# A change to a kernel

A Trainium2 kernel in raw Bass. Each change is traced through the code before it is run; then its result is given, and at the end why.

## The inputs

From the reference program:

~~~python
D_MODEL = 2048
BATCH = 1
SEQ = 256
DEPTH = 2
HEAD_DIM = 128
EPS = 1e-6
DN_QK_HEADS = 8
DN_V_HEADS = 16
DN_DK = 128
DN_DV = 128
DN_CONV = 4
DN_CHUNK = 64
SW_HEADS = 8
SW_PATTERNS = ((128, 1), (512, 4), (2048, 16))
SW_GROUPS = 3
SW_BLOCK = 128
ROPE_THETA = 500000.0
ROPE_DIM = HEAD_DIM // 4
SC_WIDTH = 3072
SC_CONV = 3
A_Q = DN_QK_HEADS * DN_DK
A_K = DN_QK_HEADS * DN_DK
A_V = DN_V_HEADS * DN_DV
A_Z = A_V
B_Q = SW_GROUPS * SW_HEADS * HEAD_DIM
B_K = SW_HEADS * HEAD_DIM
B_V = SW_HEADS * HEAD_DIM
B_Z = B_V
HYB_IN = A_Q + A_K + A_V + A_Z + 2 * DN_V_HEADS + B_Q + B_K + B_V + B_Z
HYB_MIX = A_V + B_V
N_EVEN = (DEPTH + 1) // 2
N_ODD = DEPTH // 2
DEPTH_2 = 1
SSM_WIDTH = D_MODEL // 2
SSM_GROUP = 16
SSM_GROUPS = SSM_WIDTH // SSM_GROUP
SSM_STATE = 64
DT_MIN = 0.001
DT_MAX = 0.1
ATTN_HEADS = 8
ATTN_WIDTH = ATTN_HEADS * HEAD_DIM
MOBA_BLOCK = 256
MOBA_TOPK = 3
Q_BLOCK = 128
REL_BUCKETS = 32
REL_MAX_DIST = 128
D_FF = 4 * D_MODEL
N_MOD = 6
NEG_INF = -1e30
def setup_inputs(seed=0):
    out = dict(first_inputs(seed))
    for name, value in second_inputs(seed + 1).items():
        if name != "x":
            out[name + "_2"] = value
    return out
def setup_inputs(seed=0):
    import zlib
    import numpy as np
    out = dict(_drawn_inputs(seed))
    spreads = {}
    factors = {'rel_bias_2': 3.609,
     'norm_mix_g_2': 8.0,
     'ssm_a_re_2': 64.0,
     'ssm_a_im_2': 64.0,
     'ssm_log_dt_2': 64.0,
     'ssm_b_re_2': 64.0,
     'ssm_b_im_2': 64.0,
     'ssm_c_re_2': 64.0,
     'ssm_c_im_2': 64.0,
     'w_glu_2': 2.712,
     'b_glu_2': 61.92,
     'norm_mlp_g_2': 6.132,
     'norm_final_g_2': 7.811}
    for name, (base, spread) in spreads.items():
        noise = np.random.default_rng([zlib.crc32(name.encode()), seed]).standard_normal(out[name].shape)
        drawn = base * np.exp(spread * noise) if base else spread * noise
        out[name] = __import__('jax').numpy.asarray(drawn.astype(out[name].dtype))
    for name, factor in factors.items():
        out[name] = (out[name] * factor).astype(out[name].dtype)
    return out
~~~

## The kernel

This version passes the check below. Parts that the changes do not touch are left out, as marked.

~~~python
import math
import numpy as np
import concourse.bass as bass
from concourse import mybir
P = 128
T = 256
D = 2048
KC = D // P
EPS = 1e-6
NEG = -1e30
F32 = mybir.dt.float32
F32R = mybir.dt.float32r
# ... lines 13 to 16 left out
V_HEADS = 16
# ... lines 18 to 50 left out
HYB_CONST_WIDTHS = [
# ... lines 52 to 63 left out
HYC, HYC_N = offsets(HYB_CONST_WIDTHS)
# ... lines 65 to 69 left out
def program(nc, stack, ins, out_d):
    base0 = 16512
    top = [base0]
# ... lines 73 to 86 left out
    xs = place("xs", [P, KC, 2 * T], F32R)
# ... lines 88 to 99 left out
    arena = top[0]
    hid2 = nc.alloc_sbuf_tensor_at("hid2", [P, 32, 2 * T], F32R, offset=hid_at)
    arena2 = hid_at + 32 * 2 * T * 4
    x_at = 229344 - KC * T * 4
    x_at -= x_at % 32
    x = nc.alloc_sbuf_tensor_at("x", [P, KC, T], F32, offset=x_at)
    xacc = nc.alloc_sbuf_tensor_at("xacc", [P, KC, T], F32, offset=xs_at)
    def V(name, a=0, n=None):
        at, w = VEC[name]
        n = w - a if n is None else n
        if isinstance(a, int):
            return vec[:, at + a:at + a + n]
        return vec[:, bass.ds(at + a, n)]
    def C(name):
        at, w = CST[name]
        return cst[:, at:at + w]
    ident, upper, ones = C("ident"), C("upper"), C("ones")
    top[0] = arena + 32768
    nsq0 = place("nsq0", [P, 4, T])
    nyb0 = place("nyb0", [P, 4, T])
    assert top[0] <= x_at
    top[0] = arena
    hyc = place("hyc", [P, HYC_N])
    def H(name):
        at, w = HYC[name]
        return hyc[:, at:at + w]
    cb = place("cb", [P, 4, 4 + T])
    qkv = place("qkv", [P, 4, T])
    th = place("th", [P, 4, T])
    sqq = th
    zz = place("zz", [P, 2, T])
    zs = place("zs", [P, 2, T])
    gA = place("gA", [P, 4, P])
    gB = place("gB", [P, 4, P])
    eg = place("eg", [P, 2, P])
# ... lines 135 to 140 stand in the diff
    Xm = place("Xm", [P, 4, 64])
    vn0 = place("vn0", [P, 2, P])
    wTn = place("wTn", [P, 2, P])
# ... lines 144 to 147 left out
    gcum = place("gcum", [P, V_HEADS, 2])
    gnat = place("gnat", [P, V_HEADS, 2])
    ngcum = place("ngcum", [P, V_HEADS, 2])
    beta = place("beta", [P, V_HEADS, 2])
    bhalf = place("bhalf", [P, V_HEADS, 2])
    bexp = place("bexp", [P, V_HEADS, 2])
    kdecf = place("kdecf", [P, V_HEADS, 2])
    gt = place("gt", [P, 6, 2 * V_HEADS])
# ... lines 156 to 161 left out
    bzs = place("bzs", [P, T])
    bth = place("bth", [P, T])
    yb = place("yb", [P, T])
# ... lines 165 to 173 stand in the diff
    top[0] = arena
    cc = place("cc", [P, 4, T])
    uu = place("uu", [P, 4, T])
# ... lines 177 to 179 left out
    sc_end = top[0]
    top[0] = x_at - 4 * (4 * SLAB + 512)
    ada_at = top[0]
    araw = place("araw", [P, ADA_RING, SLAB])
    aacc = place("aacc", [P, 512])
    assert sc_end <= ada_at and top[0] <= x_at
    top[0] = arena2
    norm_g = place("norm_g", [P, KC])
# ... lines 188 to 196 left out
    top[0] = second
# ... lines 198 to 208 left out
    top[0] = hid_at
# ... lines 210 to 216 left out
    top[0] = hid_at + 24 * 2 * T * 4
# ... lines 218 to 230 left out
    top[0] = second
# ... lines 232 to 234 left out
    top[0] = hid_at + 24 * 2 * T * 4
# ... lines 236 to 244 left out
    top[0] = second
# ... lines 246 to 250 left out
    def sem(name):
        return stack.enter_context(nc.semaphore(name))
    G = [stack.enter_context(nc.psum_tensor(f"gemm{n}", [P, 512], F32)) for n in range(4)]
    ps0, ps1, ps2, ps3 = [stack.enter_context(nc.psum_tensor(f"side{n}", [P, 512], F32)) for n in range(4)]
    stash = nc.dram_tensor("stash", (8, P, 4 * T), F32).ap()
# ... lines 256 to 263 left out
    loads = {n: sem("in_" + n) for n in ("first", "second", "xback", "toep", "bias", "stash", "att", "gate")}
    x_ready = sem("x_ready")
    norm_sq, norm_sum, norm_var, norm_rn, norm_bc = (sem("norm_" + n) for n in ("sq", "sum", "var", "rn", "bc"))
    norm_y, norm_hi, xs_ready = sem("norm_y"), sem("norm_hi"), sem("xs_ready")
# ... lines 268 to 270 left out
    def S(name):
        if name not in Z:
            Z[name] = sem(name)
        return Z[name]
    def wait_lo(eng, q, slot):
        wait(eng, lo_ready[slot], q + 1)
    def walk(q0, nslabs, split, hook=None, slot0=0, pool=POOL_REST, after=None):
# ... lines 278 to 303 left out
    G_FF = G_WO + 4
    assert Q_END * 4 == ins["stream"].shape[0] - RING
    DELTA_AT = {1 + int(s * 1.55): s for s in range(29)}
# ... lines 307 to 312 stand in the diff
    ADA_2 = {2 * m: m for m in range(8)}
    ADA_3 = {3 * (m // 2) + m % 2: m for m in range(8)}
    ADA_1 = {m: m for m in range(8)}
# ... lines 316 to 320 left out
    def shift_of(n):
        return {3: mod[:, 0:16], 4: mod[:, 48:64]}.get(n)
# ... lines 323 to 326 left out
    def _(sp):
        sp.dma_start(x[:], ins["x"]).then_inc(loads["first"], 16)
        sp.dma_start(vec[:], ins["vec"]).then_inc(loads["first"], 16)
        sp.dma_start(cst[:], ins["cst"]).then_inc(loads["first"], 16)
        sp.dma_start(hyc[:], ins["hyc"]).then_inc(loads["first"], 16)
        sp.dma_start(wab_at[:], ins["wab"]).then_inc(loads["first"], 16)
# ... lines 333 to 336 left out
        for slot in range(RING):
# ... lines 338 to 345 left out
        def quads(q0, n, g, at, first=0):
# ... lines 347 to 369 left out
        for slot in range(RING):
# ... lines 371 to 375 left out
    def _(pe):
        mm = nc.tensor.matmul
        def group(g, q0, nslabs, rhs, ready, hook=None, slot0=0):
            for sl in range(nslabs):
                q, slot = q0 + sl // RING, sl % RING
                wait(pe, hi_ready, 4 * q + slot + 1)
                wait_lo(pe, q, slot)
                ready(sl)
                for n in range(SLAB_N):
                    if sl == 0:
                        wait(pe, bank_freed, 4 * g + n - 3)
                    for k in range(SLAB_K):
                        xk = rhs(sl * SLAB_K + k)
                        at = (k * SLAB_N + n) * P
                        first = sl == 0 and k == 0
                        last = sl == nslabs - 1 and k == SLAB_K - 1
                        mm(G[n][:, :], wh[:, slot, at:at + P], xk, start=first, stop=False,
                           skip_group_check=True)
                        op = mm(G[n][:, T:2 * T], wl[:, slot, at:at + P], xk[:, 0:T], start=False, stop=last,
                                skip_group_check=True)
                    if n == SLAB_N - 1:
                        op.then_inc(slab_used, 1)
                    elif sl == nslabs - 1:
                        op.then_inc(bank_ready, 1)
                    if hook is not None and n % 2 == 1:
                        hook(slot0 + 2 * sl + n // 2)
        def xs_of(k):
            return xs[:, k, :]
        def xs_wait(m):
            def ready(sl):
                if sl % 2 == 0:
                    wait(pe, xs_ready, 4 * m + sl // 2 + 1)
            return ready
        def norm(n):
            for q in range(4):
                wait(pe, norm_sq, 4 * n + q + 1)
                b = norm_bufs[n][0]
                for j in range(4):
                    for c in range(2):
                        op = mm(ps0[:, c:c + 1], b[:, j, c * P:(c + 1) * P], ones[:, 0:1],
                                start=(q == 0 and j == 0 and c == 0), stop=(q == 3 and j == 3),
                                skip_group_check=True)
                op.then_inc(norm_sum, 1)
            wait(pe, norm_rn, n + 1)
# ... lines 420 to 442 stand in the diff
                for a in range(2):
                    for c in range(2):
                        op = mm(ps0[:, 2 * a + c:2 * a + c + 1], sqq[:, a, c * P:(c + 1) * P], ones[:, 0:1],
                                start=True, stop=True)
                op.then_inc(S("p_norm"), 1)
            elif s == 1:
                pe.wait_ge(S("l_rn"), it + 1)
                for j in range(4):
                    mm(ps0[:, j * P:(j + 1) * P], rn[:, j:j + 1].to_broadcast([P, P]), ident, start=True, stop=True)
                for j in range(4):
                    op = mm(ps1[:, j * P:(j + 1) * P], gsel[:, j:j + 1].to_broadcast([P, P]), upper,
# ... lines 454 to 537 left out
        def attn(k, it):
# ... lines 539 to 567 left out
            elif k == 7:
                pe.wait_ge(S("b_pt"), it + 1)
                mm(ps3[:, 0:T], vnat[:, 0:P], PT[:, 0:T], start=True, stop=False, skip_group_check=True)
                mm(ps3[:, P:T], vnat[:, P:T], PT[:, T:T + P], start=False, stop=True,
                   skip_group_check=True).then_inc(S("bp_o"), 1)
        def heads(it):
            def hook(slot):
                if slot in DELTA_AT:
                    delta(DELTA_AT[slot], it)
                if slot in ATTN_AT:
                    attn(ATTN_AT[slot], it)
            return hook
# ... lines 580 to 588 stand in the diff
        def hid_of(chunks):
            return lambda k: hid[:, chunks[k], :]
        def outa_ready(sl):
            wait(pe, S("ya_lo"), 6)
            wait(pe, S("yb_lo"), 4)
        for gi in range(3):
            group(G_OUTA + gi, Q_OUTA + 2 * gi, 8, hid_of(outa_chunks), outa_ready, heads(7), 16 * gi)
        group(G_OUTA + 3, Q_OUTA + 6, 8, hid_of(outa_chunks), outa_ready)
# ... lines 597 to 599 left out
        with pe.Fori(0, 4) as i:
            group(G_OUTB + i, Q_OUTB + i, 4, hid_of(outb_chunks), outb_ready)
# ... lines 602 to 607 left out
        with pe.Fori(0, N_SC_ITER) as j:
            for gi in range(4):
                group(G_SC + 4 * j + gi, Q_SC + 8 * j + 2 * gi, 8, xs_of, xs_wait(1))
# ... lines 611 to 620 left out
        with pe.Fori(0, 2) as i:
            group(G_U + i, Q_U + 2 * i, 8, xs_of, xs_wait(2))
        def ssm(j):
            def hook(slot):
                if slot == 0:
                    pe.wait_ge(S("m_bs"), j + 1)
                    for w in range(2):
                        op = nc.tensor.transpose(ps0[:, w * P:(w + 1) * P], bs[:, w, :], ident)
                    op.then_inc(S("mp_bt"), 1)
                for g in SUM_AT.get(slot, ()):
                    pe.wait_ge(S("m_cp"), j + 1)
                    pe.wait_ge(S("m_crs"), 8 * j + g + 1)
                    for w in range(2):
                        op = mm(ps2[:, 0:T], cpad[:, w, g * P:(g + 1) * P], crs[:, g % 2, w, :],
                                start=(g == 0 and w == 0), stop=(g == 7 and w == 1), skip_group_check=True)
                    op.then_inc(S("mp_y"), 1)
                if slot in SCAN_AT:
                    g = SCAN_AT[slot]
                    pe.wait_ge(S("m_lb"), j + 1)
                    for w in range(2):
                        op = mm((ps1, ps3)[g % 2][:, w * T:(w + 1) * T], lb[:, w, g, :], uT[:, j, :], start=True, stop=True)
                    op.then_inc(S("mp_bu"), 1)
# ... lines 643 to 651 left out
        pe.wait_ge(loads["second"], 64)
        pe.wait_ge(loads["stash"], 16 * 9)
        mm(ps0[0:8, :], rel_sb[:, :], L("onehot")[0:32, :], start=True, stop=True).then_inc(S("tp_set"), 1)
        pe.wait_ge(loads["toep"], 16 * B_HEADS)
# ... lines 656 to 693 left out
        with pe.Fori(0, FF_QUARTERS) as c:
            with pe.Fori(0, 4) as i:
                group(G_FF + 8 * c + i, Q_FF + 16 * c + 2 * i, 8, xs_of, xs_wait(3))
# ... lines 697 to 703 left out
    def _(act):
        A = nc.scalar.activation
        steps = [0]
        def link(op):
            steps[0] += 1
            op.then_inc(act_step, 1)
            act.wait_ge(act_step, steps[0])
# ... lines 711 to 713 left out
        def split(q, slot, _):
# ... lines 715 to 717 left out
            A(wh[:, slot, :], raw[:, slot, :], ACT.Copy).then_inc(hi_ready, 1)
        def evac(g, q_end):
            for n in range(SLAB_N):
# ... lines 721 to 725 left out
                A(tmp[:, n, :], G[n][:, T:2 * T], ACT.Copy).then_inc(tmp_ready, 1)
        def norm(n, m=None):
            wait(act, x_ready, X_READY[n])
            sq, y = norm_bufs[n]
            for q in range(4):
                wait(act, norm_sum, 4 * n + q)
                A(sq[:, :, :], x[:, 4 * q:4 * q + 4, :], ACT.Square).then_inc(norm_sq, 1)
            if m is None:
                return
            for q in range(4):
                act.wait_ge(norm_y, 4 * m + q + 1)
                o = xs[:, 4 * q:4 * q + 4, 0:T]
                if shift_of(n) is None:
                    A(o, y[:, :, :], ACT.Copy).then_inc(norm_hi, 1)
# ... lines 740 to 742 left out
                        op = A(o[:, j, :], y[:, j, :], ACT.Identity, bias=shift_of(n)[:, k:k + 1])
                    op.then_inc(norm_hi, 1)
        for slot in range(AHEAD):
# ... lines 746 to 768 stand in the diff
                A(th[:, 2:4, :], zz[:, :, :], ACT.Tanh, scale=0.5).then_inc(S("a_z"), 1)
            elif s == 1:
                act.wait_ge(S("d_gm"), it + 1)
                A(eg[:, :, :], ps1[:, :].rearrange("p (v c i) -> p v c i", v=2, c=2)[:, :, 1, :],
                  ACT.Exp).then_inc(S("a_eg"), 1)
                for j in range(4):
                    v, c = j // 2, j % 2
                    A(gA[:, j, :], gA[:, j, :], ACT.Exp, bias=ngcum[:, 2 * it + v, c:c + 1])
                    op = A(gB[:, j, :], gB[:, j, :], ACT.Exp, scale=-1.0, bias=gcum[:, 2 * it + v, c:c + 1])
                op.then_inc(S("a_dec"), 1)
            elif s == 3:
                act.wait_ge(S("p_nat"), it + 1)
                for j in range(4):
                    v, c = j // 2, j % 2
                    A(kb[:, j, :], ps0[:, c * P:(c + 1) * P], ACT.Copy, scale=bexp[:, 2 * it + v, c:c + 1])
# ... lines 784 to 787 left out
            elif 5 <= s < 23 and (s - 5) % 3 == 2:
                lv = (s - 5) // 3 + 1
                act.wait_ge(S("p_E"), 6 * it + lv)
                A(Em[:, :, :], ps1[:, :], ACT.Copy).then_inc(S("a_E"), 1)
            elif s == 23:
                act.wait_ge(S("p_v0"), it + 1)
                A(vn0[:, :, :], ps2[:, 0:2 * P], ACT.Copy)
                A(wTn[:, :, :], ps2[:, 2 * P:4 * P], ACT.Copy, scale=-1.0).then_inc(S("a_v0"), 1)
            elif s == 26:
                act.wait_ge(S("p_o"), it + 1)
                A(osb[:, :, :], ps1[:, :], ACT.Copy)
                A(sqo[:, :, :], ps1[:, :], ACT.Square).then_inc(S("a_o"), 1)
# ... lines 800 to 803 left out
        def attn(k, it):
            if k == 0:
                act.wait_ge(bank_freed, 12 * it + 12)
                A(bth[:, :], bb[:, 5, :], ACT.Tanh, scale=0.5).then_inc(S("ba_z"), 1)
            elif k == 2:
                act.wait_ge(S("bp_vn"), it + 1)
                A(vnat[:, :], ps3[:, 0:T], ACT.Copy).then_inc(S("b_vn"), 1)
# ... lines 811 to 815 left out
            elif k == 6:
                act.wait_ge(S("bp_pt"), it + 1)
                A(PT[:, :], ps3[:, 0:384], ACT.Copy).then_inc(S("b_pt"), 1)
            elif k == 7:
                act.wait_ge(S("yb"), it + 1)
                A(hid[:, 16 + it, 0:T], yb[:, :], ACT.Copy).then_inc(S("yb_hi"), 1)
        def heads(it):
            def hook(slot):
                if slot in DELTA_AT:
                    delta(DELTA_AT[slot], it)
                if slot in ATTN_AT:
                    attn(ATTN_AT[slot], it)
            return hook
        def hyb(h, hook=None):
# ... lines 830 to 840 stand in the diff
            if gi == 3:
                act.wait_ge(S("first_done"), 1)
                act.dma_start(x[:], ins["x"]).then_inc(loads["xback"], 16)
# ... lines 844 to 847 left out
        A(cth[:, :], V("c"), ACT.Tanh, scale=0.5).then_inc(S("ca_t"), 1)
        norm(1, 1)
        with act.Fori(0, N_SC_ITER) as j:
# ... lines 851 to 854 left out
            A(sth[:, :, :], cc[:, :, :], ACT.Tanh, scale=0.5).then_inc(S("sca_t"), 1)
            act.wait_ge(S("sc_y"), j + 1)
            A(hid[:, bass.ds(4 * j, 4), 0:T], yv[:, :, :], ACT.Copy).then_inc(S("sc_hi"), 1)
        A(trg[:, 0, :], V("log_dt"), ACT.Exp).then_inc(S("s_act"), 1)
        act.wait_ge(S("s_dve"), 1)
        A(trg[:, 2, :], trg[:, 2, :], ACT.Exp).then_inc(S("s_act"), 1)
# ... lines 861 to 868 left out
        act.dma_start(ltc[:], ins["ltc"]).then_inc(loads["second"], 16)
        act.dma_start(bb1[:], ins["b1"]).then_inc(loads["second"], 16)
        act.dma_start(bb2[:], ins["b2"]).then_inc(loads["second"], 16)
        act.dma_start(sC[:], ins["c12"]).then_inc(loads["second"], 16)
        act.dma_start(rel_sb[:], ins["rel"]).then_inc(loads["stash"], 16)
# ... lines 874 to 876 left out
        def ssm(j):
            def hook(slot):
                if slot == 0:
                    A(bs[:, 0, :], bb1[:, bass.ds(j * P, P)], ACT.Copy)
                    A(bs[:, 1, :], bb2[:, bass.ds(j * P, P)], ACT.Copy).then_inc(S("m_bs"), 1)
                elif slot == 1:
                    for w in range(2):
                        op = A(cpad[:, w, :].rearrange("p (g s) -> p g s", s=144)[:, :, 0:16],
                               sC[:, w, bass.ds(8 * j, 8), :], ACT.Copy)
                    op.then_inc(S("m_cp"), 1)
            return hook
        act.wait_ge(S("s_dve"), 2)
        with act.Fori(0, SSM_CHUNKS) as j:
# ... lines 890 to 892 left out
            act.dma_start(stash[j], stage[:, :, :]).then_inc(loads["stash"], 16)
            act.wait_ge(S("m_in"), j + 1)
            A(yg[:, :], yg[:, :], ACT.Tanh, scale=math.sqrt(2 / math.pi)).then_inc(S("m_t"), 1)
            act.wait_ge(S("m_yg"), j + 1)
            A(hid2[:, 16 + j, 0:T], uT[:, j, :], ACT.Copy).then_inc(S("m_hi"), 1)
        for i in range(2):
# ... lines 899 to 905 left out
            A(hid2[:, 4 * i:4 * i + 4, 0:T], uT[:, 4 * i:4 * i + 4, :], ACT.Copy).then_inc(S("glu_hi"), 1)
        act.wait_ge(loads["stash"], 16 * 9)
# ... lines 908 to 919 left out
        with act.Fori(0, B_HEADS) as h:
# ... lines 921 to 923 left out
            A(qvs[:, 1, :], att[:, 3 * h + 2, :], ACT.Copy).then_inc(S("t_qv"), 1)
# ... lines 925 to 931 left out
            A(mPT[:, :], ps2[:, 0:384], ACT.Copy).then_inc(S("t_pt"), 1)
            act.wait_ge(S("t_y"), h + 1)
            A(hid2[:, 8 + h, 0:T], my[:, :], ACT.Copy).then_inc(S("t_hi"), 1)
        with act.Fori(0, 4) as i:
            for gi, n, q in ((0, 4, 0), (1, 8, 1), (2, 4, 3)):
                def first_gate(slot):
                    if gi == 1 and slot == 2:
                        act.dma_start(macc[:, :, :], stash[4 + i]).then_inc(loads["gate"], 16)
                walk(Q_MRG + 4 * i + q, n, split, first_gate)
                evac(G_MRG + 3 * i + gi, Q_MRG + 4 * i + q + n // 4)
                if gi == 1:
                    act.wait_ge(bank_freed, 4 * (G_MRG + 3 * i + gi) + 4)
                    A(sg[:, :, :], sg[:, :, :], ACT.Tanh, scale=0.5)
                    act.wait_ge(loads["gate"], 16 * i + 16)
                    A(macc[:, :, :], macc[:, :, :], ACT.Tanh, scale=0.5).then_inc(S("mg_t"), 1)
            act.wait_ge(S("mrg"), i + 1)
            A(hid2[:, bass.ds(16 + 4 * i, 4), 0:T], macc[:, :, :], ACT.Copy).then_inc(S("mrg_hi"), 1)
# ... lines 949 to 952 left out
        with act.Fori(0, FF_QUARTERS) as c:
            with act.Fori(0, 4) as i:
# ... lines 955 to 957 left out
                A(hid2[:, bass.ds(4 * i, 4), 0:T], mt[:, :, :], ACT.Copy).then_inc(S("ff_hi"), 1)
# ... lines 959 to 963 left out
    def _(pool):
        def split(q, slot, mine):
# ... lines 966 to 970 left out
            nc.gpsimd.tensor_tensor(wl[:, slot, :], raw[:, slot, :], wh[:, slot, :].bitcast(F32),
                                    ALU.subtract).then_inc(lo_ready[slot], 1)
# ... lines 973 to 975 left out
        def heads(it):
            def hook(slot):
                s = DELTA_AT.get(slot)
                if s == 0:
                    nc.gpsimd.tensor_copy(gsel[:, :], gcum_g(it))
                    pool.wait_ge(S("d_nrm"), it + 1)
                    nc.gpsimd.tensor_tensor(rn[:, 0:4], nrm[:, 0:4], mhalf[:, 0:4], ALU.pow
                                            ).then_inc(S("l_rn"), 1)
                elif s == 27:
                    pool.wait_ge(S("d_onrm"), it + 1)
                    nc.gpsimd.tensor_tensor(rn[:, 4:8], nrm[:, 4:8], mhalf[:, 4:8], ALU.pow
                                            ).then_inc(S("l_orn"), 1)
            return hook
        def gcum_g(it):
            return gnat[:, bass.ds(2 * it, 2), :]
        nc.gpsimd.memset(mhalf[:, :], -0.5).then_inc(S("l_half"), 1)
        pool.wait_ge(S("l_half"), 1)
# ... lines 993 to 1001 stand in the diff
        for gi in range(4):
            walk(Q_OUTA + 2 * gi, 8, split, heads(7) if gi < 3 else None, 16 * gi, POOL_HYB,
                 None if gi < 3 else POOL_REST)
# ... lines 1005 to 1015 left out
        def tables(j):
            def hook(slot):
                if slot not in TABLE_AT:
                    return
                g = TABLE_AT[slot]
                bc, bsn = (t[:, bass.ds(8 * j + g, 1), :].rearrange("p o a -> p (o a)").unsqueeze(2)
                           .to_broadcast([P, 16, 16]) for t in (cA, sA))
                sc_, ssn = (t[:, bass.ds(8 * j + g, 1), :].to_broadcast([P, 16, 16]) for t in (cB, sB))
                pc_, ps_ = prods[g % 2]
                v = [t[:, n, :].rearrange("p (a b) -> p a b", a=16) for t in (pc_, ps_) for n in range(2)]
                pool.wait_ge(S("m_tab"), 8 * j + g + 1)
                nc.gpsimd.tensor_tensor(v[0], bc, sc_, ALU.mult)
                nc.gpsimd.tensor_tensor(v[1], bsn, ssn, ALU.mult)
                nc.gpsimd.tensor_tensor(v[2], bsn, sc_, ALU.mult)
                nc.gpsimd.tensor_tensor(v[3], bc, ssn, ALU.mult).then_inc(S("m_prod"), 1)
# ... lines 1031 to 1047 left out
    def _(dve):
        tt, ts, stt = nc.vector.tensor_tensor, nc.vector.tensor_scalar, nc.vector.scalar_tensor_tensor
        steps = [0]
        def link(op):
            steps[0] += 1
            op.then_inc(dve_step, 1)
            dve.wait_ge(dve_step, steps[0])
# ... lines 1055 to 1057 left out
        def split(q, slot, pools):
# ... lines 1059 to 1063 left out
            tt(wl[:, slot, :], raw[:, slot, :], wh[:, slot, :].bitcast(F32), ALU.subtract).then_inc(lo_ready[slot], 1)
# ... lines 1065 to 1067 left out
        def added(g):
            dve.wait_ge(bank_freed, 4 * g + 4)
        def low(out, y, hi):
            return tt(out, y, hi.bitcast(F32), ALU.subtract)
        def norm(n, m, w, into=None):
            sq, y = norm_bufs[n]
            dve.wait_ge(norm_sum, 4 * n + 4)
            ts(nrm[:, 0:2], ps0[:, 0:2], 1.0 / D, EPS, ALU.mult, ALU.add).then_inc(norm_var, 1)
            dve.wait_ge(norm_bc, n + 1)
            for q in range(4):
# ... lines 1078 to 1083 left out
                wait(dve, xs_ready, 4 * m + q)
# ... lines 1085 to 1090 left out
                hi = xs[:, 4 * q:4 * q + 4, 0:T]
                lo = xs[:, 4 * q:4 * q + 4, T:2 * T]
                if shift_of(n) is None:
                    op = low(lo, y[:, :, :], hi)
                else:
                    for j in range(4):
                        k = 4 * q + j
                        op = stt(lo[:, j, :], y[:, j, :], shift_of(n)[:, k:k + 1], hi[:, j, :].bitcast(F32),
                                 ALU.add, ALU.subtract)
                op.then_inc(xs_ready, 1)
        for slot in range(AHEAD):
            split(0, slot, POOL_HYB)
# ... lines 1103 to 1139 stand in the diff
                    if tap == 0:
                        op = ts(qkv[:, n, :], src, w, None, ALU.mult)
                    else:
# ... lines 1143 to 1151 stand in the diff
                ts(nrm[:, 0:4], ps0[:, 0:4], 4 * EPS, None, ALU.add).then_inc(S("d_nrm"), 1)
                dve.wait_ge(S("a_z"), it + 1)
                stt(zs[:, :, :], th[:, 2:4, :], 1.0, zz[:, :, :], ALU.add, ALU.mult)
            elif s == 1:
                dve.wait_ge(S("p_bc"), it + 1)
                stt(qkv[:, 0, :], qkv[:, 0, :], DK_SCALE, ps0[:, 0:T], ALU.mult, ALU.mult)
                tt(qkv[:, 1, :], qkv[:, 1, :], ps0[:, T:2 * T], ALU.mult).then_inc(S("d_qk"), 1)
                pv = ps1[:, :].rearrange("p (j i) -> p j i", j=4)
                tt(gA[:, :, :], pv, four(H("mask_t")), ALU.add)
                tt(gB[:, :, :], pv, four(H("mask_s")), ALU.add).then_inc(S("d_gm"), 1)
# ... lines 1162 to 1172 left out
            elif s == 4:
                dve.wait_ge(S("p_AT"), it + 1)
                pv = ps2[:, :].rearrange("p (j i) -> p j i", j=4)
# ... lines 1176 to 1180 left out
            elif 5 <= s < 23:
# ... lines 1182 to 1188 left out
                elif part == 1:
                    dve.wait_ge(S("p_DX"), 6 * it + lv)
                    left = Dm[:, :, :].rearrange("p j (m two b) -> p j m two b", two=2, b=b)[:, :, :, 0, :]
                    pv = ps0[:, 256:512].rearrange("p (j m b) -> p j m b", j=4, b=b)
                    tt(left, pv, left, ALU.add).then_inc(S("d_D"), 1)
# ... lines 1194 to 1201 left out
            elif s == 27:
                dve.wait_ge(S("p_osum"), it + 1)
                ts(nrm[:, 4:8], ps2[:, 0:4], 1.0 / P, EPS, ALU.mult, ALU.add).then_inc(S("d_onrm"), 1)
# ... lines 1205 to 1213 left out
        def attn(k, it):
# ... lines 1215 to 1225 left out
            elif k in (3, 4, 5):
                dve.wait_ge(S("bp_s"), 3 * it + k - 2)
                m = H("att_mask").rearrange("p (a i) -> p a i", a=3)
                if k == 3:
                    sel, pv = (slice(0, 3), slice(0, P)), ps3[:, 0:384].rearrange("p (a i) -> p a i", a=3)
                elif k == 4:
                    sel, pv = (slice(0, 2), slice(P, 3 * P)), ps3[:, :].rearrange("p (a i) -> p a i", a=2)
                else:
                    sel, pv = (slice(2, 3), slice(P, 3 * P)), ps3[:, 0:T].unsqueeze(1)
                stt(Sb[:, sel[0], sel[1]], pv, DK_SCALE, m[:, sel[0], sel[1]], ALU.mult, ALU.add
                    ).then_inc(S("b_s"), 1)
                if k == 5:
# ... lines 1238 to 1248 left out
                    ts(Pb[:, P:3 * P], Pb[:, P:3 * P], smx[:, 5:6], None, ALU.mult).then_inc(S("b_p"), 1)
            elif k == 7:
                dve.wait_ge(S("bp_o"), it + 1)
                stt(yb[:, :], ps3[:, 0:T], 0.5, bzs[:, :], ALU.mult, ALU.mult).then_inc(S("yb"), 1)
# ... lines 1253 to 1255 left out
        def heads(it):
            def hook(slot):
                if slot in DELTA_AT:
                    delta(DELTA_AT[slot], it)
                if slot in ATTN_AT:
                    attn(ATTN_AT[slot], it)
            return hook
        def hyb(h, hook=None):
            for gi in range(3):
                walk(6 * h + 2 * gi, 8, split, hook, 16 * gi, POOL_HYB)
                g = 3 * h + gi
                for n in range(4):
# ... lines 1268 to 1279 stand in the diff
                 None if gi < 3 else POOL_REST)
            if gi == 3:
                dve.wait_ge(S("ya_lo"), 8)
                ts(smx[:, 0:1], smx[:, 0:1], 0.0, None, ALU.mult).then_inc(S("first_done"), 1)
            for n in range(4):
                add(G_OUTA + gi, n, xacc[:, 4 * gi + n, :])
        with dve.Fori(0, 4) as i:
# ... lines 1287 to 1290 left out
            added(G_OUTB + i)
            dve.wait_ge(loads["xback"], 16)
# ... lines 1293 to 1302 left out
        def ada(g, m):
            dve.wait_ge(ada_in[m % ADA_RING], 16 * (2 * g + m // ADA_RING + 1))
            for k in range(2):
# ... lines 1306 to 1310 left out
                else:
                    stt(aacc[:, :], src, w, aacc[:, :], ALU.mult, ALU.add).then_inc(S("ada_used"), 1)
                    dve.wait_ge(S("ada_used"), 8 * g + m + 1)
        def beside(g, at, first=0):
            def hook(slot):
                if slot % 2 == 0 and first + slot // 2 in at:
                    ada(g, at[first + slot // 2])
            return hook
        def ada_out(g):
            dve.wait_ge(S("ada_sum"), g + 1)
            tt(mod[:, bass.ds(4 * g, 4)], ps2[:, 0:4], V("b_ada", 4 * g, 4), ALU.add).then_inc(S("ada_mod"), 1)
        with dve.Fori(0, N_SC_ITER) as j:
            restart()
            for gi in range(4):
# ... lines 1325 to 1342 left out
                elif gi == 3:
                    dve.wait_ge(S("sca_t"), j + 1)
                    link(stt(cc[:, :, :], sth[:, :, :], 1.0, cc[:, :, :], ALU.add, ALU.mult))
                    stt(yv[:, :, :], yv[:, :, :], 0.5, cc[:, :, :], ALU.mult, ALU.mult).then_inc(S("sc_y"), 1)
# ... lines 1347 to 1463 left out
        def ssm(j):
            def hook(slot):
                if slot == 0:
                    dve.wait_ge(S("mp_bt"), j + 1)
                    for w in range(2):
                        op = tt(lb[:, w, :, :], ps0[:, w * P:(w + 1) * P].unsqueeze(1).to_broadcast([P, 8, P]),
                                L("emask").unsqueeze(2).to_broadcast([P, 8, P]), ALU.mult)
                    op.then_inc(S("m_lb"), 1)
                if slot in SCAN_AT:
                    g = SCAN_AT[slot]
                    pc_, ps_ = prods[g % 2]
                    dve.wait_ge(S("m_prod"), 8 * j + g + 1)
                    tt(CS[:, 0, :], pc_[:, 0, :], pc_[:, 1, :], ALU.subtract)
                    tt(CS[:, 1, :], ps_[:, 0, :], ps_[:, 1, :], ALU.add).then_inc(S("m_tab"), 1)
                    dve.wait_ge(S("m_tab"), 8 * j + g + 3)
                    dve.wait_ge(S("mp_bu"), 8 * j + g + 1)
                    link(tt(t1[:, :, :], (ps1, ps3)[g % 2][:, :].rearrange("p (w i) -> p w i", w=2), CS[:, :, :], ALU.mult))
                    link(tt(t1[:, 0, :], t1[:, 0, :], t1[:, 1, :], ALU.add))
                    link(nc.vector.tensor_tensor_scan(rr[:, :], mag[:, bass.ds(8 * j + g, 1)].to_broadcast([P, T]),
                                                      t1[:, 0, :], 0.0, ALU.mult, ALU.add))
                    tt(crs[:, g % 2, :, :], rr[:, :].unsqueeze(1).to_broadcast([P, 2, T]), CS[:, :, :], ALU.mult
                       ).then_inc(S("m_crs"), 1)
                    dve.wait_ge(S("m_crs"), 8 * j + g + 1)
# ... lines 1487 to 1603 left out
def constant_tables():
# ... lines 1605 to 1643 left out
    top = (i < 64)
# ... lines 1645 to 1662 left out
def lay_out(i):
    f = {k: np.asarray(v) for k, v in i.items()}
    hyb = f["hyb_w_in"][0]
    order = []
    conv_order = []
    for h in range(QK_HEADS):
        qkv = [h, 8 + h, 16 + 2 * h, 17 + 2 * h]
# ... lines 1670 to 1736 left out
~~~

## The check

Each version is built for the chip and then run in the instruction-level simulator with its race detector on. The run must end, and the outputs must be finite and agree with the reference within bounds. A version can fail by a data race, a semaphore race, a deadlock, NaN or inf, wrong values, a read of memory that it has not written, or a refusal by the build. The simulator fills memory that was never written with NaN and refuses most reads of bytes that still belong to an earlier tile. The race detector takes semaphore waits and drains, with what follows from them, as order. Queue order serves between TensorE's matmuls and transposes, except in the row-tile case below; on another engine it does not order a compute instruction's write after an earlier compute instruction's read, whatever the distance. It also counts as data races, when nothing orders them, two engines on one PSUM bank and 32-partition quadrant, reads included; two matmuls from different row tiles of one tiling mode into one bank and quadrant; and two Pool instructions in which different Q7 cores both read or both write the same 16 partitions, the cores being counted from each operand's start partition. A wait on an engine's compute instruction covers its earlier compute instructions. Most reads of SBUF or PSUM bytes last written under another tensor's name are refused, padding included.

## Change 1, to the kernel above

~~~diff
--- before.py
+++ after.py
@@ -135,6 +135,7 @@
     kb = place("kb", [P, 4, P])
     kd = place("kd", [P, 2, P])
     rhsv = place("rhsv", [P, 4, P])
+    wab_off = top[0]
     AT = place("AT", [P, 4, P])
     Dm = place("Dm", [P, 4, P])
     Em = place("Em", [P, 4, P])
@@ -165,9 +166,9 @@
     smx = place("smx", [P, 8])
     osb, sqo = AT, Dm
     yh = kb
-    wab_at = nc.alloc_sbuf_tensor_at("wab", [P, KC, 32], F32, offset=arena + 4 * HYC_N + 64)
-    wabh = nc.alloc_sbuf_tensor_at("wabh", [P, KC, 32], F32R, offset=arena + 4 * HYC_N + 64 + 2048)
-    wabl = nc.alloc_sbuf_tensor_at("wabl", [P, KC, 32], F32R, offset=arena + 4 * HYC_N + 64 + 4096)
+    wab_at = nc.alloc_sbuf_tensor_at("wab", [P, KC, 32], F32, offset=wab_off)
+    wabh = nc.alloc_sbuf_tensor_at("wabh", [P, KC, 32], F32R, offset=wab_off + 2048)
+    wabl = nc.alloc_sbuf_tensor_at("wabl", [P, KC, 32], F32R, offset=wab_off + 4096)
     top[0] = arena
     nsq = place("nsq", [P, 4, T])
     nyb = place("nyb", [P, 4, T])
@@ -307,6 +308,9 @@
     ATTN_AT = {3 + 4 * k: k for k in range(8)}
     outa_chunks = list(range(0, 12)) + list(range(16, 20))
     outb_chunks = list(range(12, 16)) + list(range(20, 24))
+    TAP_AT = {17: 0, 19: 1, 21: 2, 23: 3}
+    GATE_PE, GATE_ACT = {33: 0, 39: 1}, {18: 0, 35: 1, 37: 2, 41: 3}
+    GATE_DVE = {20: 0, 34: 1, 36: 2, 38: 3, 40: 4, 42: 5}
     TABLE_AT = {s: g for g, s in enumerate((0, 1, 3, 4, 6, 8, 9, 11))}
     SCAN_AT = {s: g for g, s in enumerate((2, 3, 5, 6, 8, 10, 11, 13))}
     SUM_AT = {5: (0,), 6: (1,), 8: (2,), 10: (3,), 11: (4,), 13: (5,), 15: (6, 7)}
@@ -420,23 +424,24 @@
             for c in range(2):
                 op = mm(ps1[:, c * P:(c + 1) * P], rn[:, c:c + 1].to_broadcast([P, P]), ident, start=True, stop=True)
             op.then_inc(norm_bc, 1)
-        def gates():
-            pe.wait_ge(S("gate_dve"), 1)
-            pe.wait_ge(xs_ready, 4)
-            for c in range(2):
-                for k in range(KC):
-                    lh = xs[:, k, c * P:(c + 1) * P]
-                    ll = xs[:, k, T + c * P:T + (c + 1) * P]
-                    o = ps0[:, 32 * c:32 * c + 32]
-                    mm(o, lh, wabh[:, k, :], start=(k == 0), stop=False, skip_group_check=True)
-                    mm(o, lh, wabl[:, k, :], start=False, stop=False, skip_group_check=True)
-                    op = mm(o, ll, wabh[:, k, :], start=False, stop=(k == KC - 1), skip_group_check=True)
-            op.then_inc(S("gate_pe"), 1)
-            pe.wait_ge(S("gate_dve"), 4)
-            for c in range(2):
-                mm(ps1[:, 16 * c:16 * c + 16], upper, gnat[:, :, c], start=True, stop=True)
-                op = mm(ps1[:, 32 + 16 * c:48 + 16 * c], ones, gnat[:, :, c], start=True, stop=True)
-            op.then_inc(S("gate_pe"), 1)
+        def gates(step):
+            if step == 0:
+                pe.wait_ge(S("gate_dve"), 1)
+                for c in range(2):
+                    for k in range(KC):
+                        lh = xs[:, k, c * P:(c + 1) * P]
+                        ll = xs[:, k, T + c * P:T + (c + 1) * P]
+                        o = ps0[:, 32 * c:32 * c + 32]
+                        mm(o, lh, wabh[:, k, :], start=(k == 0), stop=False, skip_group_check=True)
+                        mm(o, lh, wabl[:, k, :], start=False, stop=False, skip_group_check=True)
+                        op = mm(o, ll, wabh[:, k, :], start=False, stop=(k == KC - 1), skip_group_check=True)
+                op.then_inc(S("gate_pe"), 1)
+            elif step == 1:
+                pe.wait_ge(S("gate_dve"), 4)
+                for c in range(2):
+                    mm(ps1[:, 16 * c:16 * c + 16], upper, gnat[:, :, c], start=True, stop=True)
+                    op = mm(ps1[:, 32 + 16 * c:48 + 16 * c], ones, gnat[:, :, c], start=True, stop=True)
+                op.then_inc(S("gate_pe"), 1)
         def delta(s, it):
             if s == 0:
                 pe.wait_ge(S("d_sq"), it + 1)
@@ -580,9 +585,8 @@
         pe.wait_ge(loads["first"], 80)
         pe.wait_ge(setup, 1)
         norm(0)
-        gates()
         for gi in range(3):
-            group(gi, 2 * gi, 8, xs_of, xs_wait(0))
+            group(gi, 2 * gi, 8, xs_of, xs_wait(0), lambda slot: gates(GATE_PE.get(slot)), 16 * gi)
         with pe.Fori(1, QK_HEADS) as h:
             for gi in range(3):
                 group(3 * h + gi, 6 * h + 2 * gi, 8, xs_of, lambda sl: None, heads(h - 1), 16 * gi)
@@ -746,23 +750,28 @@
             split(0, slot, POOL_HYB)
         act.wait_ge(loads["first"], 80)
         norm(0, 0)
-        act.wait_ge(loads["first"], 80)
-        act.wait_ge(xs_ready, 4)
-        A(wabh[:, :, :], wab_at[:, :, :], ACT.Copy).then_inc(S("gate_act"), 1)
-        act.wait_ge(S("gate_dve"), 2)
-        A(gt[:, 1, :], gt[:, 0, :], ACT.Exp, scale=-1.0).then_inc(S("gate_act"), 1)
-        A(gt[:, 3, :], gt[:, 2, :], ACT.Exp, scale=-1.0).then_inc(S("gate_act"), 1)
-        A(gt[:, 5, :], V("a_log"), ACT.Exp).then_inc(S("gate_act"), 1)
-        act.wait_ge(S("gate_dve"), 3)
-        A(gt[:, 3, :], gt[:, 3, :], ACT.Ln).then_inc(S("gate_act"), 1)
-        act.wait_ge(S("gate_dve"), 5)
-        A(bexp[:, :, :], gcum[:, :, :], ACT.Exp).then_inc(S("gate_act"), 1)
-        A(kdecf[:, :, :], kdecf[:, :, :], ACT.Exp).then_inc(S("gate_act"), 1)
-        def conv_act(h):
-            act.wait_ge(S("d_conv"), h + 1)
-            A(th[:, :, :], qkv[:, :, :], ACT.Tanh, scale=0.5).then_inc(S("a_tanh"), 1)
-            act.wait_ge(S("d_silu"), h + 1)
-            A(sqq[:, 0:2, :], qkv[:, 0:2, :], ACT.Square).then_inc(S("d_sq"), 1)
+        def gates(step):
+            if step == 0:
+                A(wabh[:, :, :], wab_at[:, :, :], ACT.Copy).then_inc(S("gate_act"), 1)
+            elif step == 1:
+                act.wait_ge(S("gate_dve"), 2)
+                A(gt[:, 1, :], gt[:, 0, :], ACT.Exp, scale=-1.0).then_inc(S("gate_act"), 1)
+                A(gt[:, 3, :], gt[:, 2, :], ACT.Exp, scale=-1.0).then_inc(S("gate_act"), 1)
+                A(gt[:, 5, :], V("a_log"), ACT.Exp).then_inc(S("gate_act"), 1)
+            elif step == 2:
+                act.wait_ge(S("gate_dve"), 3)
+                A(gt[:, 3, :], gt[:, 3, :], ACT.Ln).then_inc(S("gate_act"), 1)
+            elif step == 3:
+                act.wait_ge(S("gate_dve"), 5)
+                A(bexp[:, :, :], gcum[:, :, :], ACT.Exp).then_inc(S("gate_act"), 1)
+                A(kdecf[:, :, :], kdecf[:, :, :], ACT.Exp).then_inc(S("gate_act"), 1)
+        def conv(slot, h):
+            if slot == 26:
+                act.wait_ge(S("d_conv"), h + 1)
+                A(th[:, :, :], qkv[:, :, :], ACT.Tanh, scale=0.5).then_inc(S("a_tanh"), 1)
+            elif slot == 30:
+                act.wait_ge(S("d_silu"), h + 1)
+                A(sqq[:, 0:2, :], qkv[:, 0:2, :], ACT.Square).then_inc(S("d_sq"), 1)
         def delta(s, it):
             if s == 0:
                 act.wait_ge(bank_freed, 12 * it + 8)
@@ -830,11 +839,18 @@
             for gi in range(3):
                 walk(6 * h + 2 * gi, 8, split, hook, 16 * gi, POOL_HYB)
                 evac(3 * h + gi, 6 * h + 2 * gi + 2)
-                if gi == 0:
-                    conv_act(h)
-        hyb(0)
+        def first_head(slot):
+            gates(GATE_ACT.get(slot))
+            conv(slot, 0)
+        def both(h):
+            before = heads(h - 1)
+            def hook(slot):
+                before(slot)
+                conv(slot, h)
+            return hook
+        hyb(0, first_head)
         with act.Fori(1, QK_HEADS) as h:
-            hyb(h, heads(h - 1))
+            hyb(h, both(h))
         for gi in range(4):
             walk(Q_OUTA + 2 * gi, 8, split, heads(7) if gi < 3 else None, 16 * gi, POOL_HYB,
                  None if gi < 3 else POOL_REST)
@@ -993,9 +1009,9 @@
         for slot in range(AHEAD):
             split(0, slot, POOL_HYB)
         norm(0)
-        pool.wait_ge(S("gate_pe"), 2)
         for gi in range(3):
             walk(2 * gi, 8, split, pool=POOL_HYB)
+        pool.wait_ge(S("gate_pe"), 2)
         with pool.Fori(1, QK_HEADS) as h:
             for gi in range(3):
                 walk(6 * h + 2 * gi, 8, split, heads(h - 1), 16 * gi, POOL_HYB)
@@ -1103,37 +1119,47 @@
         dve.wait_ge(loads["first"], 80)
         ts(dnh[:, 0:1], V("dn_norm"), 0.5, None, ALU.mult).then_inc(setup, 1)
         norm(0, 0, V("norm0"))
-        dve.wait_ge(S("gate_act"), 1)
-        tt(wabl[:, :, :], wab_at[:, :, :], wabh[:, :, :].bitcast(F32), ALU.subtract).then_inc(S("gate_dve"), 1)
-        dve.wait_ge(S("gate_pe"), 1)
-        pv = ps0[:, 0:64].rearrange("p (c a h) -> p c a h", c=2, a=2)
+        link(nc.vector.memset(cb[:, :, :], 0.0))
         def ch(row):
             return gt[:, row, :].rearrange("p (c h) -> p c h", c=2)
         def hc(t):
             return t[:, :, :].rearrange("p h c -> p c h")
-        link(nc.vector.tensor_copy(ch(0), pv[:, :, 0, :]))
-        link(tt(ch(4), pv[:, :, 1, :], V("dt_bias").rearrange("p (c h) -> p c h", c=2), ALU.add))
-        stt(gt[:, 2, :], gt[:, 4, :], -1.0, gt[:, 4, :], ALU.mult, ALU.max).then_inc(S("gate_dve"), 1)
-        dve.wait_ge(S("gate_act"), 4)
-        ts(gt[:, 3, :], gt[:, 3, :], 1.0, None, ALU.add).then_inc(S("gate_dve"), 1)
-        link(ts(gt[:, 1, :], gt[:, 1, :], 1.0, None, ALU.add))
-        link(nc.vector.reciprocal(gt[:, 1, :], gt[:, 1, :]))
-        link(nc.vector.tensor_copy(hc(beta), ch(1)))
-        ts(bhalf[:, :, :], beta[:, :, :], 0.5, None, ALU.mult)
-        dve.wait_ge(S("gate_act"), 5)
-        link(stt(gt[:, 4, :], gt[:, 4, :], 0.0, gt[:, 3, :], ALU.max, ALU.add))
-        stt(hc(gnat), ch(5), -1.0, ch(4), ALU.mult, ALU.mult).then_inc(S("gate_dve"), 1)
-        dve.wait_ge(S("gate_pe"), 2)
-        pg = ps1[:, 0:64].rearrange("p (a c h) -> p a c h", a=2, c=2)
-        link(nc.vector.tensor_copy(hc(gcum), pg[:, 0]))
-        ts(ngcum[:, :, :], gcum[:, :, :], -1.0, None, ALU.mult)
-        tt(hc(kdecf), pg[:, 1], hc(gcum), ALU.subtract).then_inc(S("gate_dve"), 1)
-        dve.wait_ge(S("gate_act"), 7)
-        link(tt(bexp[:, :, :], bexp[:, :, :], beta[:, :, :], ALU.mult))
-        link(nc.vector.memset(cb[:, :, :], 0.0))
-        def conv_dve(h):
-            added(3 * h)
-            for tap in range(4):
+        def gates(step):
+            if step == 0:
+                dve.wait_ge(S("gate_act"), 1)
+                tt(wabl[:, :, :], wab_at[:, :, :], wabh[:, :, :].bitcast(F32), ALU.subtract
+                   ).then_inc(S("gate_dve"), 1)
+            elif step == 1:
+                dve.wait_ge(S("gate_pe"), 1)
+                pv = ps0[:, 0:64].rearrange("p (c a h) -> p c a h", c=2, a=2)
+                link(nc.vector.tensor_copy(ch(0), pv[:, :, 0, :]))
+                link(tt(ch(4), pv[:, :, 1, :], V("dt_bias").rearrange("p (c h) -> p c h", c=2), ALU.add))
+                stt(gt[:, 2, :], gt[:, 4, :], -1.0, gt[:, 4, :], ALU.mult, ALU.max).then_inc(S("gate_dve"), 1)
+            elif step == 2:
+                dve.wait_ge(S("gate_act"), 4)
+                ts(gt[:, 3, :], gt[:, 3, :], 1.0, None, ALU.add).then_inc(S("gate_dve"), 1)
+                link(ts(gt[:, 1, :], gt[:, 1, :], 1.0, None, ALU.add))
+                link(nc.vector.reciprocal(gt[:, 1, :], gt[:, 1, :]))
+                link(nc.vector.tensor_copy(hc(beta), ch(1)))
+                link(ts(bhalf[:, :, :], beta[:, :, :], 0.5, None, ALU.mult))
+            elif step == 3:
+                dve.wait_ge(S("gate_act"), 5)
+                link(stt(gt[:, 4, :], gt[:, 4, :], 0.0, gt[:, 3, :], ALU.max, ALU.add))
+                stt(hc(gnat), ch(5), -1.0, ch(4), ALU.mult, ALU.mult).then_inc(S("gate_dve"), 1)
+            elif step == 4:
+                dve.wait_ge(S("gate_pe"), 2)
+                pg = ps1[:, 0:64].rearrange("p (a c h) -> p a c h", a=2, c=2)
+                link(nc.vector.tensor_copy(hc(gcum), pg[:, 0]))
+                link(ts(ngcum[:, :, :], gcum[:, :, :], -1.0, None, ALU.mult))
+                tt(hc(kdecf), pg[:, 1], hc(gcum), ALU.subtract).then_inc(S("gate_dve"), 1)
+            elif step == 5:
+                dve.wait_ge(S("gate_act"), 7)
+                link(tt(bexp[:, :, :], bexp[:, :, :], beta[:, :, :], ALU.mult))
+        def conv(slot, h):
+            if slot in TAP_AT:
+                tap = TAP_AT[slot]
+                if tap == 0:
+                    added(3 * h)
                 for n in range(4):
                     w = V("dn_conv", 16 * h + 4 * n + tap, 1)
                     src = cb[:, n, 1 + tap:1 + tap + T]
@@ -1143,9 +1169,11 @@
                         op = stt(qkv[:, n, :], src, w, qkv[:, n, :], ALU.mult, ALU.add)
                 if tap < 3:
                     link(op)
-            op.then_inc(S("d_conv"), 1)
-            dve.wait_ge(S("a_tanh"), h + 1)
-            stt(qkv[:, :, :], th[:, :, :], 1.0, qkv[:, :, :], ALU.add, ALU.mult).then_inc(S("d_silu"), 1)
+                else:
+                    op.then_inc(S("d_conv"), 1)
+            elif slot == 28:
+                dve.wait_ge(S("a_tanh"), h + 1)
+                stt(qkv[:, :, :], th[:, :, :], 1.0, qkv[:, :, :], ALU.add, ALU.mult).then_inc(S("d_silu"), 1)
         def delta(s, it):
             if s == 0:
                 dve.wait_ge(S("p_norm"), it + 1)
@@ -1268,12 +1296,19 @@
                     out = (cb[:, n, 4:4 + T] if gi == 0 else
                            (zz[:, n, :] if n < 2 else bb[:, n - 2, :]) if gi == 1 else bb[:, n + 2, :])
                     add(g, n, out)
-                if gi == 0:
-                    conv_dve(h)
-        hyb(0)
+        def first_head(slot):
+            gates(GATE_DVE.get(slot))
+            conv(slot, 0)
+        def both(h):
+            before = heads(h - 1)
+            def hook(slot):
+                before(slot)
+                conv(slot, h)
+            return hook
+        hyb(0, first_head)
         with dve.Fori(1, QK_HEADS) as h:
             restart()
-            hyb(h, heads(h - 1))
+            hyb(h, both(h))
         restart()
         for gi in range(4):
             walk(Q_OUTA + 2 * gi, 8, split, heads(7) if gi < 3 else None, 16 * gi, POOL_HYB,
~~~

### Trace

1. Hunks in order.
   - Layout: `wab_off = top[0]` is taken just before `AT`. `wab_at`, `wabh` and `wabl` move from `arena + 4*HYC_N + 64` to `wab_off`, `+2048` and `+4096`.
   - Tables: `TAP_AT`, `GATE_PE`, `GATE_ACT`, `GATE_DVE` are added.
   - PE: `gates` is split into two steps hooked at slots 33 and 39 of head 0 (`ps0`, `ps1`, `gate_pe`). The wait on `xs_ready` goes.
   - ACT: gates at slots 18, 35, 37, 41. Conv tanh at slot 26 and square at slot 30. The waits on `loads["first"]` (second copy) and `xs_ready` go.
   - Pool: the `gate_pe` wait moves after head 0's walks.
   - DVE: the `cb` memset is moved earlier, gates sit at 20, 34, 36, 38, 40, 42, taps at 17 to 23, SiLU at 28.

2. Could the new gate schedule deadlock? `gate_dve` reaches 1 at DVE slot 20, after `gate_act` 1 at ACT slot 18. PE 33 waits for 1 and gives `gate_pe` 1. DVE 34 waits for that and gives `gate_dve` 2. ACT 35 waits for 2 and takes `gate_act` to 4. DVE 36 waits for 4 and gives 3. ACT 37 gives 5. DVE 38 gives 4. PE 39 waits for 4 and gives `gate_pe` 2. DVE 40 gives 5, ACT 41 gives 7, DVE 42 waits for 7. Each wait is met at a strictly lower slot. PE slot 33 lies in slab 0 of group 2, whose bank waits are 5 to 8, and group 1's adds precede DVE's third walk. The body of `walk` is left out, but the delta hooks use the same slot scheme. No cycle shows.

3. PE without `xs_ready >= 4`: does step 0 read an unready `xs`? In group 0, `xs_wait(0)` at `sl` = 0, 2, 4, 6 waits for 1, 2, 3, 4. Slot 33 comes later on the same queue, so all sixteen chunks are covered.

4. `ps0` in step 0: its last earlier reader is DVE's `ts(nrm[:, 0:2], ps0[:, 0:2], ...)`. DVE then waits on `norm_bc`, runs its walk and sends `gate_dve` 1 much later, and PE waits for that. For c = 1, `start` at k = 0 clears the bank's bits, but c = 0's sums are complete by then and their data stays, as the Trainium skill's page on PSUM states. G groups sit in other banks, so an interleaved gate does not disturb them. This closes.

5. Conv: tap 0 at slot 17 calls `added(3 * h)`, that is `bank_freed >= 12h + 4`, which follows group 0's adds. Taps 0 to 2 are linked and tap 3 increments `d_conv`. ACT 26 waits for it, DVE 28 waits for `a_tanh`, ACT 30 for `d_silu`. For h = 0 the `cb` memset is linked ahead of the adds. For h = 1 and h = 7 `qkv` is rewritten later in the head than in the old code, which ran right after slot 15, so reads by `delta` have more room. The counts h + 1 hold.

6. Now the bytes of the moved tensors. From the end of `hyc` to `AT`: `cb` 4·260·4 = 4160, `qkv` 4096, `th` 4096, `zz` 2048, `zs` 2048, `gA` 2048, `gB` 2048, `eg` 1024, `kb` 2048, `kd` 1024, `rhsv` 2048. The running sum is 4160, 8256, 12352, 14400, 16448, 18496, 20544, 21568, 23616, 24640, 26688. So `wab_off` = arena + 4·HYC_N + 26688, apart from padding.

7. What else lives there while `wab` is alive? `top[0] = arena + 32768` is followed by `nsq0` and `nyb0`, each `[P, 4, T]`, 4096 B. They cover arena+32768 to 36864 and arena+36864 to 40960. The names, and the fact that `nsq` and `nyb` at `arena` would lie on the already loaded `hyc`, make these the buffers of `norm(0)`; the line that fills `norm_bufs` is left out.

8. How large is HYC_N? The widths are left out, but uses bound them. `m = H("att_mask").rearrange("p (a i) -> p a i", a=3)` is sliced with `slice(P, 3 * P)` and must match `ps3[:, :]` as a = 2, i = 256. So i is at least 384 and `att_mask` at least 1152 wide. `mask_t` and `mask_s`, spread over the four `pv` blocks of 128, add 128 each. HYC_N is at least 1408, which is 5632 B.

9. With that minimum, `wab_off` = arena + 32320 and `wab` covers 32320 to 34368: it overlaps `nsq0` from 32768. `wabh` is 34368 to 36416, `wabl` 36416 to 38464. A larger HYC_N pushes `wab` deeper into `nsq0` or `nyb0`. It clears 40960 only when 4·HYC_N is at least 14272, that is HYC_N at least 3568, over 2100 words beyond what the printed lines require. The old place ended at arena + 4·HYC_N + 6208, at 11840 with the minimum, clear of both buffers.

10. Is the overlap live? SP issues `sp.dma_start(wab_at[:], ins["wab"])` in the first loads. ACT waits `loads["first"]` 80, so the DMA has landed. Then `norm(0, 0)` runs `A(sq[:, :, :], x[...], ACT.Square)` four times over all of `nsq0`, and DVE fills `nyb0` as `y`. Nothing loads `wab` again. At slot 18 ACT runs `A(wabh[:, :, :], wab_at[:, :, :], ACT.Copy)`. Its source bytes from arena+32768 were last written under `nsq0`.

11. Could it be a race instead? The DMA precedes the square through the wait for 80. ACT's waits on `norm_sum` and `norm_y` put the square and DVE's `y` before slot 18. PE's `nsq0` reads end before `norm_sum` 4, which precedes the `norm_y` values ACT waits for. The accesses are ordered, so the fault is the stale owner of the bytes, before any wrong gate value could be compared.

12. The later owners `AT`, `Dm`, `Em` are first used in the Fori of head 1, after the gates have finished; no extra trouble there. Forecast: the schedule and semaphores hold, but the read of `wab` at slot 18 should be refused because `norm(0)`'s scratch has overwritten part of it. The remaining doubt is the hidden HYC_N, which would have to exceed 3568 to escape.

Verdict before the run: it reads memory that it has not written, or goes out of bounds (chance of passing: 17 in 100).

### Result

The version read memory that it had not written, or went out of bounds.

~~~text
RuntimeError: Attempt to read data for sbuf tensor wab_109 (id: 66) accessed memory that's potentially conflicting with
  - nyb0_68 (line 79, 
~~~

## Trying a fix

Step 10 found this fault, with the wrong owner: `wab_109` meets `nyb0_68`, not only `nsq0`; the list is cut. So 4·HYC_N lies between 8128 and 14272. `wab` needs bytes clear of `norm(0)` and idle in head 0: `zs`, `gA` and `gB`, exactly 6144.

~~~diff
--- before.py
+++ after.py
@@ -129,4 +129,5 @@
     sqq = th
     zz = place("zz", [P, 2, T])
+    wab_off = top[0]
     zs = place("zs", [P, 2, T])
     gA = place("gA", [P, 4, P])
@@ -136,5 +137,4 @@
     kd = place("kd", [P, 2, P])
     rhsv = place("rhsv", [P, 4, P])
-    wab_off = top[0]
     AT = place("AT", [P, 4, P])
     Dm = place("Dm", [P, 4, P])
~~~

Now `wab` starts 12288 bytes lower and ends below arena + 30720, and `wabh` below 32768. Only `wabl` might touch `nsq0`, but DVE writes it after `norm_sum` 4. The printed writes to `zs`, `gA` and `gB` begin in head 1, after `gate_pe` 2. A left-out use of these tiles, or a late `delta` read of `qkv` meeting the taps, could still fail. Chance of passing: 84 in 100.

The patched version passed the check.

The pass confirms that the weights at the start of `zs` escape the norm's scratch, and shows no second fault behind the first; it was not run on a chip. It cures the fault and keeps the gate and conv schedule. It gives up only early use of `zs`, `gA` and `gB`, which head 0's gates now need. "not only `nsq0`" claims too much: no run shows `wab` meeting `nsq0`, and the cut list does not rule it out. The byte counts of the try take `place` to leave no padding between these tensors; its body is left out.

## Why change 1 failed

The rule that decides the case is the check's own: most reads of SBUF or PSUM bytes last written under another tensor's name are refused, ACT's `Copy` of `wab_at` among them. In the passing kernel `wab` ended at arena + 4·HYC_N + 2112, below the scratch at arena + 32768, although it too was read after the norm. A chip would be harmed too, by the code's own order: overwritten weights would feed the gates. That was not run.

The trace in hindsight. Steps 9 and 10 decided it: `wab` at its new place meets the first norm's scratch while still needed.

Step 10 is false in "Its source bytes from arena+32768 were last written under `nsq0`". That used the minimum HYC_N of 1408. By the message HYC_N is above 2032, so `wab` starts above arena+34816, padding aside, and arena+32768 is not among its bytes.

The result settles the doubt of step 12: HYC_N is below 3568. By step 9, 3568 itself would have escaped, so "exceed" in step 12 is off by one. The message also bears out step 7's guess about the left-out `norm_bufs` line for `nyb0`; it does not show `nsq0`. Step 8's bound rested on uses, the widths being left out; step 2 rested on the unseen body of `walk`. The patched version keeps the moved gates and conv, and its pass supports steps 2 to 5.

To carry over. When a tensor at a fixed offset is moved within a hand-laid arena, add up its new byte range and compare it with every other tensor written between its load and its last read, including those placed by another `top[0]` reset.
